# A change to a kernel

A Trainium2 kernel in raw Bass. Each change is traced through the code before it is run; then its result is given, and at the end why.

## The inputs

From the reference program:

~~~python
D_MODEL = 1024
BATCH = 1
SEQ = 2048
DEPTH = 1
DEC_BATCH = 1
DEC_SEQ = 64
PAST_LEN = 512
CHUNK = 64
QBLOCK = 128
HEAD_DIM = 64
N_HEADS = (D_MODEL // 2) // HEAD_DIM
N_KV_HEADS = 2
IDX_HEADS = 8
IDX_DIM = 32
TOPK_MAX = 256
MEM_TOKENS = 256
MEM_HEADS = 4
MEM_WIDTH = MEM_HEADS * HEAD_DIM
POOL_WIDTH = D_MODEL // 4
POOL_GROUPS = 4
POOL_WINDOWS = (2, 4, 8, 16)
POOL_HIST = 15
ATTN_WIDTH = N_HEADS * HEAD_DIM
MIX_WIDTH = POOL_WIDTH + ATTN_WIDTH + MEM_WIDTH
D_FF = 2816
CONV_W = 3
ROPE_THETA = 500000.0
ROT_DIM = HEAD_DIM // 4
IDX_ROT_DIM = IDX_DIM // 4
EPS = 1e-6
SPLITS = (POOL_WIDTH, N_HEADS * HEAD_DIM, N_KV_HEADS * HEAD_DIM, N_KV_HEADS * HEAD_DIM,
          IDX_HEADS * IDX_DIM, IDX_DIM, IDX_HEADS, MEM_WIDTH)
IN_WIDTH = sum(SPLITS)
kernel_name = "hybrid_pool_dsa_memory_streaming_step"
~~~

The reference program's inputs, by name, type and shape:

~~~text
x_prompt: float32 [1, 2048, 1024]
x_sample: float32 [1, 64, 1024]
mem_prompt: float32 [1, 256, 1024]
cache_k: float32 [1, 1, 512, 2, 64]
cache_v: float32 [1, 1, 512, 2, 64]
cache_kidx: float32 [1, 1, 512, 32]
cache_mem_k: float32 [1, 1, 256, 4, 64]
cache_mem_v: float32 [1, 1, 256, 4, 64]
state_pool: float32 [1, 1, 15, 256]
state_ffn_conv: float32 [1, 1, 2, 5632]
norm1: float32 [1, 1024]
w_in: float32 [1, 1024, 1576]
q_norm: float32 [1, 64]
k_norm: float32 [1, 64]
pool_w: float32 [1, 4, 64, 64]
pool_scale: float32 [1, 256]
mem_norm: float32 [1, 1024]
w_mem_k: float32 [1, 1024, 256]
w_mem_v: float32 [1, 1024, 256]
mem_q_norm: float32 [1, 64]
mem_k_norm: float32 [1, 64]
w_out: float32 [1, 1024, 1024]
norm2: float32 [1, 1024]
w_up: float32 [1, 1024, 5632]
conv_w: float32 [1, 3, 5632]
conv_b: float32 [1, 5632]
w_down: float32 [1, 2816, 1024]
~~~

## The kernel

This version passes the check below. Parts that the changes do not touch are left out, as marked.

~~~python
import math
import numpy as np
from contextlib import ExitStack
import concourse.bass as bass
import concourse.mybir as mybir
from concourse.alu_op_type import AluOpType as ALU
F32, F32R, I32 = mybir.dt.float32, mybir.dt.float32r, mybir.dt.int32
ACT = mybir.ActivationFunctionType
AX = mybir.AxisListType
P = 128
D, SEQ, TS, PAST = 1024, 2048, 64, 512
ROWS = SEQ + TS
KC = D // P
NB = SEQ // P
HD, NH, NKV = 64, 8, 2
GQ = NH // NKV
IH, ID = 8, 32
MT, MH = 256, 4
# ... lines 19 to 27 left out
LS = PAST + TS
# ... lines 29 to 32 left out
HALVINGS = 8
FAR = 1.0e30
NEVER = 1.0e38
RING = 3
BRACKET = 0.55
# ... lines 38 to 42 left out
    def step(self, instruction):
        instruction.then_inc(self.sem, 1)
        self.done = self.done + 1
        self.eng.wait_ge(self.sem, self.done)
RSQRT_SEED = 1597463007.0
def rsqrt(dve, st, r, v, t, signal=None):
# ... lines 49 to 52 left out
        last = dve.scalar_tensor_tensor(r, t, 1.5, r, ALU.add, ALU.mult)
# ... lines 54 to 64 left out
    def sb(self, name, shape, dt=F32):
        return self.ctx.enter_context(self.nc.sbuf_tensor(f"{self.tag}_{name}", shape, dt))
    def ps(self, name, shape, dt=F32):
        return self.ctx.enter_context(self.nc.psum_tensor(f"{self.tag}_{name}", shape, dt))
# ... lines 69 to 199 left out
                dve.tensor_copy(keep["mv"][:, 0, i, :], kv[:, i, 256:512]).then_inc(kv_out, 1)
# ... lines 201 to 219 left out
def split_rows(dve, st, out, x, n, signal=None):
    st.step(dve.tensor_copy(out[:, :, 0:n], x))
    last = dve.tensor_tensor(out[:, :, n:2 * n], x, out[:, :, 0:n].bitcast(F32), ALU.subtract)
    if signal is not None:
        last.then_inc(signal, 1)
def split_index(dve, st, out, x, key, signal=None):
    hi, lo = ((0, 2), (1, 3)) if key else ((0, 1), (2, 3))
    part = lambda n: out[:, :, ID * n:ID * n + ID]
    for n in hi:
        first = dve.tensor_copy(part(n), x)
    st.step(first)
    for n in lo:
        last = dve.tensor_tensor(part(n), x, part(hi[0]).bitcast(F32), ALU.subtract)
# ... lines 233 to 236 left out
def phase_project(nc, t, keep):
    with ExitStack() as ctx:
# ... lines 239 to 272 left out
        def pipeline(main=None, prepare=None, turn=None, finish=None, root=None, weights=None, loop=None, steps=None):
# ... lines 274 to 276 left out
            def pair(i):
# ... lines 278 to 317 left out
        def _(sp):
            def load_rows(n, u, T):
                sp.dma_start(x[0:T, u, :], xrows("x_prompt", "x_sample", "b (n p) d -> (b n) p d", n, T)).then_inc(x_loaded[u], 16)
            def load_rope(n, u, T):
                if T == P:
                    src = t["rope_table"][0:SEQ].rearrange("(n p) w -> n p w", p=P)[bass.ds(n, 1)].rearrange("n p w -> p (n w)")
                else:
                    src = t["rope_table"][PAST:LS]
# ... lines 326 to 340 left out
            ):
                sp.dma_start(dst, src, allow_slow_non_contiguous=len(dst.shape) == 2).then_inc(consts, 16)
# ... lines 343 to 385 left out
        def _(act):
            def split_weights():
                act.wait_ge(gain_loaded, 16)
                for c in range(KC):
                    act.wait_ge(w_loaded[c % RAW], 16 * (c // RAW + 1))
                    act.activation(whi[:, c, :], wraw[:, c % RAW, :], ACT.Identity, scale=gain[:, c:c + 1]).then_inc(w_hi, 1)
# ... lines 392 to 400 left out
            def scale(n, u, T, i):
# ... lines 402 to 406 left out
                for g, (a, b) in enumerate(GROUPS):
                    act.wait_ge(product, 4 * n + g + 1)
                    act.activation(pr[0:T, u, a:b], ps_g[0:T, g, 0:b - a], ACT.Identity, scale=rs[0:T, u:u + 1]).then_inc(product_read, 1)
            def place(n, u, T, i):
                act.wait_ge(turned_stored, 32 * n)
                for g in (0, 2, 4):
                    act.wait_ge(turned, N_T * n + g + 1)
                    src = ps_t[:, 0, :].rearrange("p (s n) -> p s n", n=P)[:, :, 0:T]
                    act.activation(sT[:, 4 * g:4 * g + 4, 0:T], src, ACT.Copy).then_inc(read_act, 1)
# ... lines 416 to 419 left out
        def _(pe):
# ... lines 421 to 437 left out
            def turn_stack(n, u, T, i):
# ... lines 439 to 451 left out
                first = isinstance(n, int) and n == 0
# ... lines 453 to 465 left out
        def _(dve):
# ... lines 467 to 469 left out
            def split_weights():
                for c in range(KC):
                    dve.wait_ge(w_hi, c + 1)
                    dve.scalar_tensor_tensor(wlo[:, c, :], wraw[:, c % RAW, :], gain[:, c:c + 1], whi[:, c, :].bitcast(F32),
                                             ALU.mult, ALU.subtract).then_inc(w_lo, 1)
# ... lines 475 to 489 left out
            def rotate(x1, x2, both, cos, sin, w):
                T, heads, half = x1.shape
# ... lines 492 to 495 left out
                last = dve.tensor_tensor(both, a, b, ALU.add)
                st.step(last)
            def prepare(n, u, T, i):
# ... lines 499 to 517 left out
                qi = row[:, QI0:WI0].rearrange("p (h d) -> p h d", d=ID)
                rotate(qi[:, :, 0:4], qi[:, :, 4:8], qi[:, :, 0:8], rope[0:T, u, 32:40], rope[0:T, u, 40:48], 8)
                w_at = keep["w8"][0:T, bass.ds(n, 1), :].rearrange("p n h -> p (n h)")
                dve.tensor_scalar(w_at, row[:, WI0:QM0], (IH * ID) ** -0.5, None, ALU.mult).then_inc(heads_ready, 1)
# ... lines 522 to 526 left out
            def place(n, u, T, i):
                dve.wait_ge(turned_stored, 32 * n)
                src = ps_t[:, 1, :].rearrange("p (s n) -> p s n", n=P)[:, :, 0:T]
                for g in (1, 3, 5):
                    k = min(4, NSLOT - 4 * g)
                    dve.wait_ge(turned, N_T * n + g + 1)
                    dve.tensor_copy(sT[:, 4 * g:4 * g + k, 0:T], src[:, 0:k, :]).then_inc(read_dve, 1)
# ... lines 534 to 540 left out
def segments(width):
    count = -(-width // 512)
# ... lines 543 to 547 left out
        self.n, self.sample = n, n == NB
        self.T = TS if self.sample else P
        self.S = LS if self.sample else P * (n + 1)
        self.segs = segments(self.S)
        self.tiles = [(a, min(a + P, self.S)) for a in range(0, self.S, P)]
        self.keep = TOPK_S if self.sample else (TOPK_P if self.S > TOPK_P else 0)
# ... lines 554 to 556 left out
BLOCKS = [Rows(n) for n in range(NB + 1)]
def phase_attend(nc, t, keep):
    with ExitStack() as ctx:
        m = Pool_(nc, ctx, "att")
        kT, kiT = m.sb("kT", [P, NKV, SEQ], F32R), m.sb("kiT", [P, SEQ], F32R)
        v = m.sb("v", [P, NB, NKV * HD])
        qi = m.sb("qi", [P, 2, IH, P], F32R)
        qa = m.sb("qa", [P, 2, 12, P], F32R)
        qb = m.sb("qb", [P, 2, 12, P], F32R)
        relu = m.sb("relu", [P, RING, 4, 512])
        scores, work = m.sb("scores", [P, 2, SEQ]), m.sb("work", [P, SEQ])
        mask = m.sb("mask", [P, 2, SEQ])
        probs = m.sb("probs", [P, 3, SEQ])
        pT = m.sb("pT", [P, 2, NB, P])
        top, idle = m.sb("top", [P, 8]), m.sb("idle", [P, 1])
# ... lines 572 to 581 stand in the diff
        sums, inv = m.sb("sums", [P, 2, 12]), m.sb("inv", [P, 2, 12])
# ... lines 583 to 588 stand in the diff
        raw_scores, relu_ready, paired = m.sem("raw_scores"), m.sem("relu_ready"), m.sem("paired")
        seg_kept, scores_taken, pool_steps = m.sem("seg_kept"), m.sem("scores_taken"), m.sem("pool")
        logits, masked, exp_done = m.sem("logits"), m.sem("masked"), m.sem("exp_done")
        turned, copied, pv_done, rows_ready = m.sem("turned"), [m.sem("copied0"), m.sem("copied1")], m.sem("pv_done"), m.sem("rows_ready")
        stored, dve_steps, tie_steps, general_steps = m.sem("stored"), m.sem("dve"), m.sem("ties"), m.sem("general")
        ident = keep["ident"]
        KEY_LOADS, TABLE_LOADS, Q_LOADS = 6, 3, 6
        NHEADS = NH + 1
        INDEX_LEAD = 3
# ... lines 598 to 616 left out
        def index_share(slot):
            b = ahead(BLOCKS[0], (slot + INDEX_LEAD) // NHEADS + 2)
            if b is None:
                return None, []
            total, part = IH * len(b.segs), (slot + INDEX_LEAD) % NHEADS
            return b, list(range(total * part // NHEADS, total * (part + 1) // NHEADS))
        def pick_share(slot):
            b, part = ahead(BLOCKS[0], (slot + 1) // NHEADS + 1), (slot + 1) % NHEADS
# ... lines 625 to 630 stand in the diff
            count = len(b.groups) if h < NH else 2
            for g in range(count):
                if g == 2 and exponentials:
                    exponentials()
                    exponentials = None
                if g and between:
# ... lines 637 to 640 left out
                if h == 9:
                    tiles, dst = (4, 2)[g], rowsT[:, 4 * g:4 * g + (4, 2)[g], 0:b.T]
# ... lines 643 to 645 left out
                else:
                    seq = NHEADS * b.n + h
                    if seq >= 2:
                        act.wait_ge(pv_done, seq - 1)
# ... lines 650 to 655 left out
                for w, dst, src in pieces:
                    src = src.rearrange("p (s n) -> p s n", n=P)[:, :, 0:b.T]
# ... lines 658 to 665 left out
        def _(sp):
            sT = t["sT"].rearrange("n p (s w) -> s p n w", w=P)
            for n in range(2):
                sp.dma_start(qi[:, n, :, :].bitcast(F32), t["sT"][n].rearrange("p (s w) -> p s w", w=P)[:, SLOT_QI:SLOT_QI + IH, :]).then_inc(qi_loaded[n], 16)
# ... lines 670 to 672 left out
            last = t["sT"][NB].rearrange("p (s w) -> p s w", w=P)
            sp.dma_start(keep["ksT"][:, :, PAST:LS].bitcast(F32), last[:, SLOT_K:SLOT_KI, 0:TS]).then_inc(keys_loaded, 16)
            sp.dma_start(keep["kisT"][:, PAST:LS].bitcast(F32), last[:, SLOT_KI, 0:TS]).then_inc(keys_loaded, 16)
            sp.dma_start(v[:, :, :], t["new_v_prompt"].rearrange("l b (n p) h d -> p (l b n) (h d)", p=P)).then_inc(keys_loaded, 16)
            sp.dma_start(keep["vs"][0:TS, 4, :], t["new_v_sample"].rearrange("l b s h d -> (l b s) (h d)")).then_inc(keys_loaded, 16)
            def load_index(n):
# ... lines 679 to 681 left out
                if n >= 2:
                    sp.wait_ge(raw_scores, IH * segs_before[n - 1])
                src = t["sT"][n].rearrange("p (s w) -> p s w", w=P)
                sp.dma_start(qi[:, u, :, 0:b.T].bitcast(F32), src[:, SLOT_QI:SLOT_QI + IH, 0:b.T]).then_inc(qi_loaded[u], 16)
            def load(b):
# ... lines 687 to 689 left out
                src = t["sT"][b.n].rearrange("p (s w) -> p s w", w=P)
                for a, slot, count in ((0, SLOT_Q, 8), (8, SLOT_QM, 4)):
                    sp.dma_start(qa[:, u, a:a + count, 0:b.T].bitcast(F32), src[:, slot:slot + count, 0:b.T]).then_inc(q_loaded[u], 16)
                    for lo, hi in ((0, HD), (HD, P)):
                        sp.dma_start(qb[lo:hi, u, a:a + count, 0:b.T].bitcast(F32), src[P - hi:P - lo, slot:slot + count, 0:b.T]).then_inc(q_loaded[u], 16)
            load(BLOCKS[0])
            sp.dma_start(halves[:, :], t["halves"]).then_inc(tables_loaded, 16)
            sp.dma_start(places[:, :], t["places"]).then_inc(tables_loaded, 16)
# ... lines 698 to 701 left out
            for b in BLOCKS:
                load_index(b.n + 4)
                for g in range(2):
                    e, count = bank_reads(group_index(b, 9, g))
                    sp.wait_ge(copied[e], count)
# ... lines 707 to 711 left out
        def _(pool):
            st = Steps(pool, pool_steps)
            def weigh(b, s, half):
                w = b.segs[s][1] - b.segs[s][0]
                group = 2 * (segs_before[b.n] + s) + half
                at = relu[0:b.T, group % RING, :, 0:w]
                pool.wait_ge(relu_ready, 4 * group + 4)
# ... lines 719 to 721 left out
            for b in BLOCKS:
                for s, (lo, hi) in enumerate(b.segs):
                    first_four, last_four = weigh(b, s, 0), weigh(b, s, 1)
                    pool.tensor_tensor(last_four, first_four, last_four, ALU.add).then_inc(paired, 1)
                    pool.wait_ge(paired, segs_before[b.n] + s + 1)
                    st.step(pool.tensor_tensor(last_four[:, 0:2], last_four[:, 0:2], last_four[:, 2:4], ALU.add))
                    if s == 0 and b.n >= 2:
                        pool.wait_ge(scores_taken, b.n - 1)
                    pool.tensor_tensor(scores[0:b.T, b.n % 2, lo:hi], last_four[:, 0], last_four[:, 1], ALU.add).then_inc(seg_kept, 1)
            pool.wait_ge(seg_kept, segs_before[-1])
        @block.tensor
        def _(pe):
            def index_pieces(b, numbers):
                for i in numbers:
                    if i == 0:
# ... lines 737 to 752 stand in the diff
                ins.then_inc(logits, 1)
            def segment_logits(b, h, s):
                u, T = b.n % 2, b.T
                keys = keep["ksT"] if b.sample else kT
# ... lines 757 to 765 stand in the diff
                if h == NH:
                    memory_logits(b)
                else:
                    for s in range(min(2, len(b.segs))):
                        segment_logits(b, h, s)
            def turn_group(index, pieces, T):
                e, count = bank_reads(index)
                if count > 1:
                    pe.wait_ge(copied[e], count - 1)
                for i, (src, width) in enumerate(pieces):
                    ins = pe.transpose(ps_p[0:width, e, P * i:P * i + T], src, ident[0:T, 0:T])
                ins.then_inc(turned, 1)
            def head_values(b, h, other, numbers, later):
                u, T = b.n % 2, b.T
                seq = NHEADS * b.n + h
                pe.wait_ge(exp_done, seq + 1)
                if h < NH:
                    groups, src = b.groups, probs[0:T, seq % 3, :]
                else:
                    groups = [[(P * i, P * i + P) for i in range(4 * g, 4 * g + 4)] for g in range(2)]
                    src = probs[0:T, seq % 3, :]
                def turn(g):
                    turn_group(group_index(b, h, g), [(src[:, lo:hi], hi - lo) for lo, hi in groups[g]], T)
                def multiply(g):
                    e, count = bank_reads(group_index(b, h, g))
                    pe.wait_ge(copied[e], count)
                    if g == 0 and h % GQ == 0:
                        pe.wait_ge(rows_ready, 3 * b.n + h // GQ)
# ... lines 794 to 806 stand in the diff
                    turn(g)
                for g in range(len(groups)):
                    if rest:
                        segment_logits(*rest.pop(0))
                    ins = multiply(g)
                    if g == len(groups) - 1:
                        ins.then_inc(pv_done, 1)
                    if g + 2 < len(groups):
                        turn(g + 2)
                    index_pieces(other, numbers[g:g + 1])
                for segment in rest:
                    segment_logits(*segment)
                index_pieces(other, numbers[len(groups):])
            def rows_turned(b):
                pe.wait_ge(rows_ready, 3 * b.n + 3)
# ... lines 822 to 824 left out
            for b in BLOCKS[0:2]:
                index_pieces(b, range(IH * len(b.segs)))
            pe.wait_ge(keys_loaded, 16 * KEY_LOADS)
            for slot in range(-INDEX_LEAD, 0):
                index_pieces(*index_share(slot))
            for first_heads in heads[0:2]:
                early_logits(*first_heads)
            for i, b, h, _, later in slots():
                if later:
                    early_logits(*later)
                other, numbers = index_share(i)
                index_pieces(other, numbers[0:2])
                if h == 0 and b.n:
                    rows_turned(BLOCKS[b.n - 1])
                head_values(b, h, other, numbers[2:], later)
            rows_turned(BLOCKS[NB])
        @block.scalar
        def _(act):
            def index_relu(b, pieces):
                T = b.T
                for piece in pieces:
                    i, s = IH * segs_before[b.n] + piece, piece // IH
                    lo, hi = b.segs[s]
                    group = i // 4
                    act.wait_ge(raw_scores, i + 1)
# ... lines 850 to 856 stand in the diff
                seq = NHEADS * b.n + h
                if h < NH:
                    row = probs[0:T, seq % 3, 0:b.S]
                    act.activation(row, row, ACT.Exp, bias=neg[0:T, u, h:h + 1], scale=-1.0, accum_out=sums[0:T, u, h:h + 1]).then_inc(exp_done, 1)
                    return
                for mh in range(MH):
                    row = probs[0:T, seq % 3, MT * mh:MT * mh + MT]
                    ins = act.activation(row, row, ACT.Exp, bias=neg[0:T, u, 8 + mh:9 + mh], accum_out=sums[0:T, u, 8 + mh:9 + mh])
                ins.then_inc(exp_done, 1)
            for b in BLOCKS[0:2]:
                index_relu(b, range(IH * len(b.segs)))
# ... lines 868 to 870 left out
            for i, b, h, after, _ in slots():
                if h == 0 and b.n:
                    copy_groups(act, BLOCKS[b.n - 1], 9)
                other, numbers = index_share(i)
# ... lines 875 to 880 left out
        def _(dve):
            st = Steps(dve, dve_steps)
            def pick(b, part):
                T, S = b.T, b.S
                row, at, low_work = scores[0:T, b.n % 2, 0:S], mask[0:T, b.n % 2, 0:S], work[0:T, 0:S]
                col = lambda x, i=0: x[0:T, i:i + 1]
# ... lines 887 to 889 left out
                if not b.keep:
                    if part == 0:
                        st.step(dve.memset(at, 0.0))
                        dve.memset(mask[0:CHUNK, b.n % 2, S - CHUNK:S], MASKED).then_inc(scores_taken, 1)
                        dve.wait_ge(scores_taken, b.n + 1)
                    return
                if part == 0:
# ... lines 897 to 899 left out
                    for s, (lo, hi) in enumerate(b.segs):
                        last = dve.bn_stats(stats[0:T, s, :], row[:, lo:hi])
                    st.step(last)
                    if not b.sample:
                        dve.memset(scores[0:CHUNK, b.n % 2, S - CHUNK:S], UNSEEN)
                    st.step(dve.bn_aggr(moments[0:T, :], stats[0:T, 0:len(b.segs), :].rearrange("p s n -> p (s n)")))
                    st.step(dve.tensor_scalar(col(sigma).bitcast(I32), col(moments, 1).bitcast(I32), 0.5, SQRT_SEED, ALU.mult, ALU.add))
                    st.step(dve.tensor_scalar(steps[0:T, :], halves[0:T, :], col(sigma), None, ALU.mult))
                    st.step(dve.tensor_scalar(col(mids, 1), col(quantiles, b.n), col(sigma), col(moments), ALU.mult, ALU.add))
                elif part <= HALVINGS:
                    r = part
                    st.step(dve.tensor_scalar(low_work, row, col(mids, r), None, ALU.is_gt, ALU.add, accum_out=col(counts, r)))
                    if r < HALVINGS:
                        st.step(dve.tensor_scalar(col(back), col(counts, r), b.keep - 0.5, col(steps, r - 1), ALU.is_ge, ALU.mult))
                        st.step(dve.tensor_scalar(col(mids, r + 1), col(back), col(steps, r), col(mids, r), ALU.subtract, ALU.add))
                elif part == HALVINGS + 1:
                    st.step(dve.tensor_scalar(far[0:T, :], counts[0:T, :], b.keep - 0.5, FAR, ALU.is_ge, ALU.mult))
                    st.step(dve.tensor_tensor(mids[0:T, :], mids[0:T, :], far[0:T, :], ALU.add))
                    st.step(dve.tensor_reduce(col(bound), mids[0:T, :], AX.X, ALU.min))
                    st.step(dve.tensor_scalar(low_work, row, col(bound), None, ALU.is_gt, ALU.add, accum_out=col(above)))
                elif part == HALVINGS + 2:
                    st.step(dve.scalar_tensor_tensor(low_work, low_work, -FAR, row, ALU.mult, ALU.add))
                    st.step(dve.tensor_scalar(col(place), col(above), -1.0, b.keep - 1.0, ALU.mult, ALU.add))
                elif part == HALVINGS + 3:
                    take_next(b, st, 0)
                elif part == HALVINGS + 4:
                    leave_out_rest(b, st)
                    st.step(dve.tensor_scalar(col(failed), col(place), 7.5, None, ALU.is_gt))
                else:
                    with dve.If(failed_rows(st) > 0):
                        more_places(b)
                    dve.memset(idle[:, :], 0.0).then_inc(scores_taken, 1)
                    dve.wait_ge(scores_taken, b.n + 1)
            def take_next(b, own, start):
                T, left = b.T, work[0:b.T, 0:b.S]
                own.step(dve.max(top[0:T, :], left))
                own.step(dve.tensor_scalar(beyond[0:T, :], places[0:T, start:start + 8], place[0:T, 0:1], NEVER, ALU.is_gt, ALU.mult))
                own.step(dve.tensor_tensor(wanted[0:T, :], top[0:T, :], beyond[0:T, :], ALU.subtract))
                own.step(dve.match_replace(left, wanted[0:T, :], left, -FAR))
            def leave_out_rest(b, own):
                T, S = b.T, b.S
                own.step(dve.tensor_scalar(mask[0:T, b.n % 2, 0:S], work[0:T, 0:S], -0.5 * FAR, MASKED, ALU.is_gt, ALU.mult))
                if not b.sample:
                    own.step(dve.memset(mask[0:CHUNK, b.n % 2, S - CHUNK:S], MASKED))
            def failed_rows(steps_of):
                steps_of.step(dve.transpose(failedT[:, :], failed[:, :]))
                with nc.allow_low_precision(reason="counts of rows"):
                    steps_of.step(dve.tensor_reduce(failures[:, :], failedT[:, :], AX.X, ALU.add))
                parts = [dve.value_load(failures[q:q + 1, 0:1], min_val=0, max_val=64) for q in range(0, P, 32)]
                return dve.snap(parts[0] + parts[1] + parts[2] + parts[3])
            def more_places(b, starts=(8,), more=(16, 24)):
                own = Steps(dve, tie_steps)
# ... lines 952 to 962 left out
            def take_largest(b):
                T = b.T
                row, at, cur = scores[0:T, b.n % 2, 0:b.S], mask[0:T, b.n % 2, 0:b.S], work[0:T, 0:b.S]
                own = Steps(dve, general_steps)
# ... lines 967 to 969 left out
                with dve.Fori(0, rounds) as i:
# ... lines 971 to 973 left out
                    own.step(dve.match_replace(cur, top[0:T, :], cur, TAKEN))
                own.done = 2 + 2 * rounds
                own.step(dve.tensor_scalar(at, cur, TAKEN_BELOW, MASKED, ALU.is_ge, ALU.mult))
                dve.sem_clear(general_steps)
            def mask_logits(b, h, part):
                u, T = b.n % 2, b.T
                first = logit_count(b, h, 0)
                seq = NHEADS * b.n + h
                if part == 0 and seq >= 3:
                    dve.wait_ge(turned, last_group(seq - 3) + 1)
                if h == NH:
# ... lines 985 to 994 stand in the diff
                lo, width, count = b.units[part][0][0], b.units[part][0][1] - b.units[part][0][0], len(b.units[part])
                last = part == len(b.units) - 1
# ... lines 997 to 1004 stand in the diff
                u, T = b.n % 2, b.T
                dve.wait_ge(pv_done, NHEADS * b.n + (GQ * (q + 1) if q < 2 else NHEADS))
# ... lines 1007 to 1022 stand in the diff
                mask_logits(*first_heads, 0)
            for i, b, h, _, later in slots():
                if h == 0 and b.n:
                    divide(BLOCKS[b.n - 1], 2)
                if h in (4, 8):
                    divide(b, h // GQ - 1)
                coming, parts = pick_share(i)
                if later:
                    mask_logits(*later, 0)
                for part in parts[0:1]:
# ... lines 1033 to 1039 left out
NS, SUB = 3, HALF // 3
PROMPT_1 = SEQ - HALF
EDGES = [(a, min(a + P, HALF)) for a in range(0, HALF, P)]
def first(i):
    return isinstance(i, int) and i == 0
def iterations(eng, body, count, steps=None, peel=1):
# ... lines 1046 to 1054 left out
        steps.done = start + (count - (peel - 1)) * per
def row_tiles(ch, starts):
    tiles = []
    cuts = sorted(set(starts) | ({PROMPT_1} if ch else set()) | {HALF})
    for lo, hi in zip(cuts[:-1], cuts[1:]):
        for a in range(lo, hi, P):
            w = min(P, hi - a)
            sample = ch == 1 and a >= PROMPT_1
            tiles.append((a, w, "sample" if sample else "prompt", a - PROMPT_1 if sample else HALF * ch + a))
    return tiles
def phase_mix(nc, t, ch, ident, ones, hT, nhi, nlo, raw_up, up_hi, up_lo, diag):
    with ExitStack() as ctx:
# ... lines 1067 to 1074 left out
        pair = lambda name: [m.sem(f"{name}{u}") for u in range(2)]
# ... lines 1076 to 1082 left out
        def _(sp):
# ... lines 1084 to 1097 left out
            for half in range(2):
                sp.wait_ge(w_lo[half], KC // 2 - early)
                sp.dma_start(raw_up[:, half, :, :], up_columns(t, half, 0)).then_inc(up_loaded[half], 16)
        @block.gpsimd
        def _(pool):
            st = Steps(pool, pool_steps)
            def split(hi, lo, raw, ready):
                st.step(pool.tensor_tensor(hi, raw, ones[:, 0:1].unsqueeze(1).broadcast_to([P, KC, P]), ALU.mult))
                pool.tensor_tensor(lo, raw, hi.bitcast(F32), ALU.subtract).then_inc(ready, 1)
# ... lines 1107 to 1115 left out
            for q in range(4):
                e, half = q // 2, q % 2
                pool.wait_ge(up_loaded[half], 16)
# ... lines 1119 to 1147 left out
        def _(act):
# ... lines 1149 to 1152 left out
            def keep(i):
                for u in range(2):
# ... lines 1155 to 1157 left out
                    src = ps_h[:, u, :, 0:SUB]
                    act.activation(sq[:, u, :].rearrange("p (s n) -> p s n", s=NS), src, ACT.Square)
                    act.activation(hT[:, bass.ds(2 * i + u, 1), :].rearrange("p c (s n) -> p (c s) n", s=NS), src, ACT.Copy).then_inc(kept[u], 1)
            iterations(act, keep, KC // 2)
        @block.vector
        def _(dve):
# ... lines 1164 to 1166 left out
            for k in range(KC):
                dve.wait_ge(mix_hi, k + 1)
                dve.tensor_tensor(nlo[:, k, :], nlo[:, k, :].bitcast(F32), nhi[:, k, :].bitcast(F32), ALU.subtract).then_inc(mix_lo, 1)
            def add(i):
                for u in range(2):
# ... lines 1172 to 1176 left out
                    dve.tensor_tensor(acc[:, :], acc[:, :], sq[:, u, :], ALU.add).then_inc(added[u], 1)
# ... lines 1178 to 1195 left out
def phase_feed(nc, t, ch, ident, ones, hT, nhi, nlo, raw_up, up_hi, up_lo, diag, conv, hist):
    with ExitStack() as ctx:
# ... lines 1198 to 1203 left out
        idle = m.sb("idle", [P, 2])
# ... lines 1205 to 1213 left out
        wide = ps_u[:, 1, :, :].rearrange("p s n -> p (s n)")
# ... lines 1215 to 1220 left out
        def _(sp):
            sp.dma_start(gain[:, :], t["norm2"].rearrange("l (c p) -> p (l c)", p=P), allow_slow_non_contiguous=True).then_inc(gain_loaded, 16)
            def load(it):
                if not first(it):
                    for half in range(2):
                        if not (isinstance(it, int) and it == 1):
                            sp.wait_ge(up_ready, 4 * it - 5 + half)
                        sp.dma_start(raw_up[:, half, :, :], up_columns(t, half, it)).then_inc(raw_loaded[half], 16)
# ... lines 1229 to 1247 left out
        def _(pool):
            st = Steps(pool, pool_steps)
            def split(hi, lo, raw, ready):
                st.step(pool.tensor_tensor(hi, raw, ones[:, 0:1].unsqueeze(1).broadcast_to(list(raw.shape)), ALU.mult))
                pool.tensor_tensor(lo, raw, hi.bitcast(F32), ALU.subtract).then_inc(ready, 1)
# ... lines 1253 to 1258 left out
            def body(it):
                if first(it):
                    return
                for q in range(4):
                    e, half = q // 2, q % 2
# ... lines 1264 to 1280 left out
        def _(pe):
            def unit(it, q):
                half = q % 2
# ... lines 1284 to 1330 left out
        def _(act):
            def body(it):
                act.wait_ge(tap_ready, it + 1)
                for q in range(4):
                    e, half = q // 2, q % 2
# ... lines 1336 to 1347 left out
                    act.activation(gv[:, half, :].rearrange("p (s n) -> p s n", s=NS), ps_u[:, half, :, 0:SUB], ACT.Identity,
                                   scale=taps[:, 4 + half, e:e + 1], bias=taps[:, 6 + half, e:e + 1]).then_inc(based, 1)
# ... lines 1350 to 1367 left out
        def _(dve):
# ... lines 1369 to 1372 left out
            def body(it):
                dve.tensor_copy(taps[:, :, :], conv[:, :, bass.ds(it * 2, 2)]).then_inc(tap_ready, 1)
                dve.wait_ge(tap_ready, it + 1)
                for q in range(4):
                    e, half = q // 2, q % 2
# ... lines 1378 to 1394 left out
                    if half:
# ... lines 1396 to 1399 left out
                        dve.tensor_tensor(a_lo[:, e, :], gv[:, 1, :], a_hi[:, e, :].bitcast(F32), ALU.subtract).then_inc(a_ready, 1)
                        dve.wait_ge(a_ready, 2 * it + e + 1)
            def add(it):
                for j in range(KC * NS):
# ... lines 1404 to 1406 left out
                    dve.tensor_tensor(at, at, ps_d[:, j % 2, 0:SUB], ALU.add).then_inc(partial_read[j % 2], 1)
            dve.wait_ge(gain_loaded, 16)
            dve.wait_ge(spread, 1)
            for c in range(KC):
                if c >= 2:
                    dve.wait_ge(n_lo[c % 2], c // 2)
                dve.scalar_tensor_tensor(gv[:, c % 2, :], hT[:, c, :], gain[:, c:c + 1], wide[:, 0:HALF], ALU.mult, ALU.mult).then_inc(normed, 1)
                if c % 2:
                    dve.wait_ge(n_hi, c)
                    dve.tensor_tensor(nlo[:, c - 1, :], gv[:, 0, :], nhi[:, c - 1, :].bitcast(F32), ALU.subtract).then_inc(n_lo[0], 1)
            for u in range(2):
                dve.memset(idle[:, u:u + 1], 0.0).then_inc(partial_read[u], 1)
            iterations(dve, body, NIT, steps=st)
            add(NIT - 1)
def load_conv(nc, t, ident, ones, conv, hist):
    with ExitStack() as ctx:
        m = Pool_(nc, ctx, "conv")
        FU = 2 * FT
        rows = m.sb("rows", [P, 2, P])
        before = m.sb("before", [2 * FU, P])
        ps = m.ps("ps", [P, 3, 512])
# ... lines 1428 to 1438 left out
        def _(pe):
            pe.wait_ge(loaded, 64)
            for n in range(3):
                src = before[:, :] if n == 2 else rows[0:2 * FU, n, :]
                pe.transpose(ps[:, n, 0:2 * FU], src, ident[0:2 * FU, 0:2 * FU]).then_inc(turned, 1)
        @block.vector
        def _(dve):
            dve.wait_ge(turned, 3)
            for n in range(2):
                dve.tensor_copy(conv[:, 4 * n:4 * n + 4, :].rearrange("p j f -> p (j f)"), ps[:, n, 0:2 * FU]).then_inc(done, 1)
            dve.tensor_copy(hist[1][:, :, :].rearrange("p j f -> p (j f)"), ps[:, 2, 0:2 * FU]).then_inc(done, 1)
# ... lines 1450 to 1452 left out
def store_conv(nc, t, ident, hist):
    with ExitStack() as ctx:
        m = Pool_(nc, ctx, "tail")
        FU = 2 * FT
        rows = m.sb("rows", [2 * FU, 2, P])
        ps = m.ps("ps", [2 * FU, 2, 512])
# ... lines 1459 to 1461 left out
        def _(pe):
            for n in range(2):
                pe.transpose(ps[:, n, 0:P], hist[n][:, :, :].rearrange("p j f -> p (j f)"), ident[:, :]).then_inc(turned, 1)
        @block.vector
        def _(dve):
            dve.wait_ge(turned, 2)
            dve.tensor_copy(rows[:, :, :], ps[:, :, 0:P]).then_inc(kept, 1)
# ... lines 1469 to 1482 left out
def program(nc, t):
    t["sT"] = nc.dram_tensor("scratch_sT", (NB + 1, P, NSLOT * P), F32).ap()
# ... lines 1485 to 1492 left out
                "vs": k.sb("vs", [P, 5, NKV * HD]),
                "mkT": k.sb("mkT", [P, 2, MH, MT], F32R),
                "mv": k.sb("mv", [P, 2, 2, MH * HD]),
# ... lines 1496 to 1522 left out
    lo, hi = -8.0, 8.0
    for _ in range(60):
        mid = 0.5 * (lo + hi)
        lo, hi = (mid, hi) if 0.5 * (1.0 + math.erf(mid / math.sqrt(2.0))) < share else (lo, mid)
    return lo
def constants():
# ... lines 1529 to 1531 left out
    for half in (8, 4):
# ... lines 1533 to 1537 left out
    band, first, old = [], [], []
    for w in WINDOWS:
        inside = (s <= r) & (s > r - w)
        band.append(inside / f(w) - (s == r))
        first.append(inside / np.minimum(w, r + 1).astype(f) - (s == r))
        old.append(((s - P) > r - w)[96:] / f(w))
    halves = np.broadcast_to(f(BRACKET) * f(0.5) ** np.arange(HALVINGS, dtype=f), (P, HALVINGS))
    quantiles = np.zeros((P, NB + 1), f)
    for n, b in enumerate(BLOCKS):
        for r in range(P):
            seen = b.S - CHUNK if r < CHUNK and not b.sample else b.S
            if b.keep:
                quantiles[r, n] = normal_quantile(1 - (b.keep - 4.5) / seen)
    places = np.broadcast_to(np.arange(32, dtype=f), (P, 32))
    return {"halves": halves.astype(f), "quantiles": quantiles, "places": places.astype(f), "rope_table": np.concatenate(table, 1).astype(f), "band": np.array(band, f), "band_first": np.array(first, f),
            "band_old": np.array(old, f)}
def kernel(**inputs):
    import concourse.bacc as bacc
    from concourse.bass_utils import run_bass_kernel_spmd
    nc = bacc.Bacc("TRN2", target_bir_lowering=False, num_devices=1)
    arrays, t = {}, {}
    for name, a in list(inputs.items()) + list(constants().items()):
        a = np.ascontiguousarray(a)
        arrays[f"in_{name}"] = a
        t[name] = nc.dram_tensor(f"in_{name}", a.shape, mybir.dt.from_np(a.dtype), kind="ExternalInput").ap()
# ... lines 1563 to 1567 left out
~~~

## The check

Each version is built for the chip and then run in the instruction-level simulator with its race detector on. The run must end, and the outputs must be finite and agree with the reference within bounds. A version can fail by a data race, a semaphore race, a deadlock, NaN or inf, wrong values, a read of memory that it has not written, or a refusal by the build. The simulator fills memory that was never written with NaN and refuses most reads of bytes that still belong to an earlier tile.

## Change 1, to the kernel above

~~~diff
--- before.py
+++ after.py
@@ -572,10 +572,9 @@
         mids, counts, steps = m.sb("mids", [P, HALVINGS + 1]), m.sb("counts", [P, HALVINGS + 1]), m.sb("steps", [P, HALVINGS])
         halves, places = m.sb("halves", [P, HALVINGS]), m.sb("places", [P, 32])
         wanted = m.sb("wanted", [P, 8])
-        ps_i, ps_l, ps_far = m.ps("ps_i", [P, 2, 512]), m.ps("ps_l", [P, 2, 512]), m.ps("ps_far", [P, 512])
+        ps_i, ps_l = m.ps("ps_i", [P, 512]), m.ps("ps_l", [P, 4, 512])
         stats, moments, sigma = m.sb("stats", [P, 4, 6]), m.sb("moments", [P, 2]), m.sb("sigma", [P, 1])
         quantiles, back = m.sb("quantiles", [P, NB + 1]), m.sb("back", [P, 1])
-        far, beyond = ps_far[:, 0:HALVINGS + 1], ps_far[:, 32:40]
         bound, above, place = m.sb("bound", [P, 1]), m.sb("above", [P, 1]), m.sb("place", [P, 1])
         failed, failedT, failures = m.sb("failed", [P, 32]), m.sb("failedT", [P, 32]), m.sb("failures", [P, 1], I32)
         peaks, neg = m.sb("peaks", [P, 2, 1]), m.sb("neg", [P, 2, 12])
@@ -583,6 +582,7 @@
         rows = m.sb("rows", [P, 768])
         rowsT = m.sb("rowsT", [P, 6, P])
         ps_p, ps_o = m.ps("ps_p", [P, 2, 512]), m.ps("ps_o", [P, 512])
+        far, beyond = ps_o[:, 256:256 + HALVINGS + 1], ps_o[:, 288:296]
         keys_loaded, q_loaded = m.sem("keys_loaded"), [m.sem("q_loaded0"), m.sem("q_loaded1")]
         qi_loaded, index_keys_loaded = [m.sem("qi_loaded0"), m.sem("qi_loaded1")], m.sem("index_keys_loaded")
         tables_loaded = m.sem("tables_loaded")
@@ -625,6 +625,9 @@
             return b, SPREAD[part] if b and part < len(SPREAD) else ()
         def unit_count(b, h, k):
             return units_before[b.n] + h * len(b.units) + k
+        def pair_of(b, h, k):
+            count = unit_count(b, h, k)
+            return 2 * (count % 2), count - 1
         def logit_count(b, h, s):
             return NH * segs_before[b.n] + b.n + h * len(b.segs) + s
         def copy_groups(act, b, h, between=None, exponentials=None):
@@ -737,16 +740,17 @@
                         pe.wait_ge(qi_loaded[b.n % 2], 16 * (b.n // 2 + 1))
                     lo, hi = b.segs[i // IH]
                     count = IH * segs_before[b.n] + i
-                    if count >= 2:
-                        pe.wait_ge(relu_ready, count - 1)
+                    if count:
+                        pe.wait_ge(relu_ready, count)
                     keys = keep["kisT"] if b.sample else kiT
-                    pe.matmul(ps_i[0:b.T, count % 2, 0:hi - lo], qi[:, b.n % 2, i % IH, 0:b.T], keys[:, lo:hi],
+                    pe.matmul(ps_i[0:b.T, 0:hi - lo], qi[:, b.n % 2, i % IH, 0:b.T], keys[:, lo:hi],
                               start=True, stop=True).then_inc(raw_scores, 1)
             def memory_logits(b):
                 u, T = b.n % 2, b.T
-                pe.wait_ge(masked, unit_count(b, NH, 0))
+                pair, read = pair_of(b, NH, 0)
+                pe.wait_ge(masked, read)
                 for mh in range(MH):
-                    out = ps_l[0:T, mh // 2, 256 * (mh % 2):256 * (mh % 2) + 256]
+                    out = ps_l[0:T, pair + mh // 2, 256 * (mh % 2):256 * (mh % 2) + 256]
                     keys = keep["mkT"][:, 1 if b.sample else 0, mh, :]
                     pe.matmul(out, qa[:, u, 8 + mh, 0:T], keys, start=True, stop=False)
                     ins = pe.matmul(out, qb[:, u, 8 + mh, 0:T], keys, start=False, stop=True)
@@ -757,9 +761,10 @@
                 lo, hi = b.segs[s]
                 if h == 0 and s == 0:
                     pe.wait_ge(q_loaded[u], 16 * Q_LOADS * (b.n // 2 + 1))
-                if s % 2 == 0:
-                    pe.wait_ge(masked, unit_count(b, h, s // 2))
-                out = ps_l[0:T, s % 2, 0:hi - lo]
+                pair, read = pair_of(b, h, s // 2)
+                if s % 2 == 0 and read > 0:
+                    pe.wait_ge(masked, read)
+                out = ps_l[0:T, pair + s % 2, 0:hi - lo]
                 pe.matmul(out, qa[:, u, h, 0:T], keys[:, h // GQ, lo:hi], start=True, stop=False)
                 pe.matmul(out, qb[:, u, h, 0:T], keys[:, h // GQ, lo:hi], start=False, stop=True).then_inc(logits, 1)
             def early_logits(b, h):
@@ -794,13 +799,14 @@
                     for i, (lo, hi) in enumerate(groups[g]):
                         k = 4 * g + i
                         if h < NH:
-                            values = (keep["vs"] if b.sample else v)[0:hi - lo, k, :]
+                            j = h // GQ
+                            values = (keep["vs"] if b.sample else v)[0:hi - lo, k, HD * j:HD * j + HD]
                             slot, first, last = h % GQ, k == 0, k == len(b.tiles) - 1
                         else:
                             slot, tile = k // 2, k % 2
-                            values = keep["mv"][:, 1 if b.sample else 0, tile, P * (slot // 2):P * (slot // 2) + P]
+                            values = keep["mv"][:, 1 if b.sample else 0, tile, HD * slot:HD * slot + HD]
                             first, last = tile == 0, tile == 1
-                        ins = pe.matmul(ps_o[0:T, P * slot:P * slot + P], pT[0:hi - lo, seq % 2, k, 0:T], values, start=first, stop=last)
+                        ins = pe.matmul(ps_o[0:T, HD * slot:HD * slot + HD], pT[0:hi - lo, seq % 2, k, 0:T], values, start=first, stop=last)
                     return ins
                 rest = [(*later, s) for s in range(2, len(later[0].segs))] if later and later[1] < NH else []
                 for g in range(min(2, len(groups))):
@@ -850,7 +856,7 @@
                     if i % 4 == 0 and group >= RING:
                         before = group - RING
                         act.wait_ge((paired, seg_kept)[before % 2], before // 2 + 1)
-                    act.activation(relu[0:T, group % RING, i % 4, 0:hi - lo], ps_i[0:T, i % 2, 0:hi - lo], ACT.Relu).then_inc(relu_ready, 1)
+                    act.activation(relu[0:T, group % RING, i % 4, 0:hi - lo], ps_i[0:T, 0:hi - lo], ACT.Relu).then_inc(relu_ready, 1)
             def exponentials(b, h):
                 u, T = b.n % 2, b.T
                 act.wait_ge(masked, unit_count(b, h + 1, 0) if h < NH else units_before[b.n + 1])
@@ -985,10 +991,11 @@
                     if part == 1:
                         return
                     dve.wait_ge(logits, first + 1)
+                    pair, _ = pair_of(b, NH, 0)
                     for half in range(2):
-                        dve.tensor_reduce(neg[0:T, u, 8 + 2 * half:10 + 2 * half], ps_l[0:T, half, :].rearrange("p (h n) -> p h n", n=MT), AX.X, ALU.max,
+                        dve.tensor_reduce(neg[0:T, u, 8 + 2 * half:10 + 2 * half], ps_l[0:T, pair + half, :].rearrange("p (h n) -> p h n", n=MT), AX.X, ALU.max,
                                           negate=True)
-                    dve.tensor_copy(probs[0:T, seq % 3, 0:MH * MT].rearrange("p (a n) -> p a n", a=2), ps_l[0:T, :, :]).then_inc(masked, 1)
+                    dve.tensor_copy(probs[0:T, seq % 3, 0:MH * MT].rearrange("p (a n) -> p a n", a=2), ps_l[0:T, pair:pair + 2, :]).then_inc(masked, 1)
                     return
                 if part >= len(b.units):
                     return
@@ -997,8 +1004,9 @@
                 if part:
                     dve.wait_ge(masked, unit_count(b, h, part))
                 dve.wait_ge(logits, first + 2 * part + count)
+                pair, _ = pair_of(b, h, part)
                 wide = lambda x: x[:, lo:lo + count * width].rearrange("p (s n) -> p s n", s=count)
-                dve.tensor_tensor_reduce(wide(probs[0:T, seq % 3, :]), ps_l[0:T, 0:count, 0:width], wide(mask[0:T, u, :]), -1.0,
+                dve.tensor_tensor_reduce(wide(probs[0:T, seq % 3, :]), ps_l[0:T, pair:pair + count, 0:width], wide(mask[0:T, u, :]), -1.0,
                                          peaks[0:T, seq % 2, 0:1] if part else 3.0e38, ALU.add, ALU.min,
                                          neg[0:T, u, h:h + 1] if last else peaks[0:T, seq % 2, 0:1]).then_inc(masked, 1)
             def divide(b, q):
@@ -1007,16 +1015,10 @@
                 if q == 0 and b.n:
                     dve.wait_ge(turned, groups_before[b.n])
                 st.step(dve.reciprocal(inv[0:T, u, 4 * q:4 * q + 4], sums[0:T, u, 4 * q:4 * q + 4]))
-                src = ps_o[0:T, :].rearrange("p (h d) -> p h d", d=P)
+                src = ps_o[0:T, 0:GQ * HD].rearrange("p (h d) -> p h d", d=HD)
                 dst = rows[0:T, 256 * q:256 * q + 256].rearrange("p (h d) -> p h d", d=HD)
                 scale = inv[0:T, u, 4 * q:4 * q + 4].unsqueeze(2).broadcast_to([T, 4, HD])
-                if q < 2:
-                    dve.tensor_tensor(dst, src[:, :, HD * q:HD * q + HD], scale, ALU.mult).then_inc(rows_ready, 1)
-                    return
-                for mh in range(MH):
-                    o = HD * (mh % 2)
-                    ins = dve.tensor_tensor(dst[:, mh], src[:, mh, o:o + HD], scale[:, mh], ALU.mult)
-                ins.then_inc(rows_ready, 1)
+                dve.tensor_tensor(dst, src, scale, ALU.mult).then_inc(rows_ready, 1)
             pick(BLOCKS[0], 0)
             pick(BLOCKS[1], 0)
             for first_heads in heads[0:2]:
~~~

### Trace

1. The diff in order.
 - PSUM tiles: `ps_i` goes from 2 banks to 1, `ps_l` from 2 to 4, and `ps_far` goes away.
 - `far` and `beyond` become columns 256:265 and 288:296 of `ps_o`.
 - `pair_of` is new: a bank pair of `ps_l` and a `masked` count.
 - `index_pieces`: the wait becomes `relu_ready >= count`, and the output has no bank index.
 - `memory_logits` and `segment_logits` take their bank and wait from `pair_of`.
 - `multiply`: value slices and `ps_o` slots are HD wide.
 - ACT relu reads the single `ps_i` bank.
 - DVE `mask_logits` reads `pair`.
 - `divide` reads `ps_o[0:T, 0:256]` in one instruction.

2. Banks. Before: 2+2+1+2+1 = 8. After: `ps_i` 1, `ps_l` 4, `ps_p` 2, `ps_o` 1 = 8, of 8 per partition. It fits.

3. Does `pair_of` guard `ps_l`? A unit numbered c writes pair 2*(c%2) after `masked >= c-1`. Unit c-2, the last user of that pair, raises `masked` to c-1 when its DVE read completes. For c = 0 the count is -1 and for c = 1 it is 0; `read > 0` skips both. For c = 7 the pair is 2 and the wait is 6, which unit 5 satisfies. Segment s uses bank `pair + s % 2`, and DVE reads `pair:pair + count`. In `memory_logits` the four heads fill `pair` and `pair+1`, two per bank, each finished before the next starts. Closed by `pe.wait_ge(masked, read)`.

4. Are the narrower values right? For head h, j = h // 4 picks columns HD*j of `v`, the ones the old divide chose as `src[:, :, HD * q:HD * q + HD]`. For memory, the old code took 128 columns at P*(slot//2) and then offset HD*(mh%2), which is HD*slot in total. The new slice `HD * slot` is the same. Slots cover 0:256, and `divide` reads 4 slots of 64. The order between PE and DVE stays with `pv_done` and `rows_ready`. Values agree.

5. Can a matmul damage `far`? `start=True` clears only written-bits over the bank, not data, as the Trainium skill's PSUM page states, and DVE writes ignore the bits. Matmul output stays in columns 0:256. So the bytes of `far` and `beyond` survive.

6. Is the shared bank ordered? DVE writes `far` in part 9 and `beyond` in `take_next`, during slots in which PE runs `multiply` into `ps_o`. The picks of `pick_share` lie between `mask_logits(*later, 0)` and the next slot; no printed wait ties them to `pv_done` or holds PE back until they end. The PSUM page says a TensorE write beside a VectorE access to one bank and quadrant collides even at disjoint columns. This is a possible conflict that depends on timing and on what the detector checks.

7. Does one `ps_i` bank have correct counts? Piece c waits `relu_ready >= c`, so the relu of piece c-1 is done. The ACT relu waits `raw_scores >= i + 1`. As a data hazard this closes. But PE now depends on ACT one piece back rather than two, so the order of the two queues has to be checked.

8. The slot's queue orders. PE:
 `index_pieces(other, numbers[0:2])`
 `if h == 0 and b.n: rows_turned(BLOCKS[b.n - 1])`
 `head_values(...)`
 ACT:
 `if h == 0 and b.n: copy_groups(act, BLOCKS[b.n - 1], 9)`
 `other, numbers = index_share(i)`
 and then the relus of those numbers in lines partly left out. So at h == 0 ACT first copies the transposed rows of the previous block, which PE has to transpose in `rows_turned`, after its first two pieces. Question: can PE issue both pieces before ACT's copy?

9. Block 1, h = 0, slot 9 (9 slots per block). `index_share`: (9+3)//9+2 = 3, part 3; block 3 has S = 512, one segment, total 8. The range is 8*3//9 = 2 to 8*4//9 = 3, so numbers = [2]. A single piece waits for the relu of piece 1, which belongs to slot 8 and is therefore ahead of the copy on ACT. No stall here.

10. Block 2, h = 0, slot 18. (18+3)//9+2 = 4, part 3; block 4 has S = 640, `count = -(-640 // 512)` = 2 segments, total 16. The range is 48//9 = 5 to 64//9 = 7, so numbers = [5, 6]. Blocks 0 to 3 have one segment each, so `segs_before[4]` = 4 and the global counts are 37 and 38. Piece 37 waits `relu_ready >= 37`, met by relus 0 to 36 from earlier slots. Piece 38 waits `relu_ready >= 38`, which is the relu of piece 37. Under the old `count - 1` it waited for 37 and went through.

11. Who gives the 38th increment? Only ACT's `index_relu` for number 5, which comes from `index_share(18)`, evaluated after `copy_groups(act, BLOCKS[1], 9)`. That copy passes no `between`, so no relu runs inside it. It takes `ps_p` data that `turn_group` makes in `rows_turned(BLOCKS[1])`, placed on PE after piece 38. The copy's own `turned` wait stands in left-out lines, but it has to follow those transposes. PE thus waits for ACT's relu, ACT waits for PE's transposes: a cycle. `slots()` and `ahead` are unprinted; step 9's numbering follows their printed use, `NHEADS * b.n + h`, and the call arguments.

12. Does anything break the cycle? DVE and Pool do not raise `relu_ready`. ACT handles its instructions in order. PE's reordering covers only weight loads, not a matmul past a semaphore wait. The cycle stands. Later h = 0 slots would have two or more pieces as well (block 8 ahead has 3 segments, total 24: 8 to 10).

13. Weighing. The cycle at slot 18 is met on every schedule, since it follows from program order alone. The bank sharing of step 6 could occur earlier, during the block 2 picks, but only if accesses overlap and are judged by bank. The certain fault ranks first: the forecast is that PE and ACT wait on each other for ever at block 2, head 0.

Verdict before the run: it deadlocks (chance of passing: 4 in 100).

### Result

The version failed with a data race.

~~~text
PsumBankConflict: PSUM bank conflict (core 0): PE WRITE(att_ps_o) and the earlier DVE READ(att_ps_o) both use PSUM bank 7, partitions 0-31, and nothing orders them: the earlier instruction is DVE instruction #1282 and engine PE is only synchronized with DVE instructions through #1263.
Prior Instruction I-11566 : DVE TensorTensor wait:S[att_dve]>=33 out=[dt.float32@att_mids_set:[[9, 128], [1, 9]]] in=[dt.float32@att_mids_set:[[9, 128], [1, 9]], dt.float32@att_ps_o_set+256:[[512, 128], [1, 9]]] op=AluOpType.add  update:S[att_dve]++1
Current Instruction I-3975 :  PE Matmult wait:S[att_copied1]>=8 out=[dt.float32@att_ps_o_set+192:[[512, 128], [1, 64]]] in=[dt.float32@att_v_set:[[2048, 128], [1, 64]], dt.float32@att_pT_set:[[4096, 128], [1, 128]]] start_tensor_calc=True stop_tensor_calc=False tile_size=(128, 128) tile_position=(0, 0) 
~~~

## Trying a fix

Step 6 found this: I-11566 reads `far`, `ps_o` column 256, while I-3975 writes column 192 in bank 7. Both scratch views belong in SBUF; `stats` is free after `bn_aggr`. Steps 10 and 11 found the hidden cycle, so `rows_turned` must precede the pieces.

~~~diff
--- before.py
+++ after.py
@@ -583,5 +583,6 @@
         rowsT = m.sb("rowsT", [P, 6, P])
         ps_p, ps_o = m.ps("ps_p", [P, 2, 512]), m.ps("ps_o", [P, 512])
-        far, beyond = ps_o[:, 256:256 + HALVINGS + 1], ps_o[:, 288:296]
+        spare = stats[:, :, :].rearrange("p s n -> p (s n)")
+        far, beyond = spare[:, 0:HALVINGS + 1], spare[:, 16:24]
         keys_loaded, q_loaded = m.sem("keys_loaded"), [m.sem("q_loaded0"), m.sem("q_loaded1")]
         qi_loaded, index_keys_loaded = [m.sem("qi_loaded0"), m.sem("qi_loaded1")], m.sem("index_keys_loaded")
@@ -840,7 +841,7 @@
                     early_logits(*later)
                 other, numbers = index_share(i)
-                index_pieces(other, numbers[0:2])
                 if h == 0 and b.n:
                     rows_turned(BLOCKS[b.n - 1])
+                index_pieces(other, numbers[0:2])
                 head_values(b, h, other, numbers[2:], later)
             rows_turned(BLOCKS[NB])
~~~

Picks no longer touch PSUM, and `stats` has 24 columns, enough for 0:9 and 16:24, each written before its read and ordered by DVE steps. At head 0, ACT's copy finds its transposes before PE asks for the next relu. The remaining risk is the left-out ACT order: two early pieces now need the first relu before group 0 is copied. That order is likely, so passing is favoured. Chance of passing: 77 in 100.

The patched version deadlocked.

~~~text
DeadlockException: Deadlock detected!
simulate(): machine quiescent with 10 timeline(s) still parked — deadlock:
  Core 0: PE waits for ACT, ACT waits for PE.
  The program has branches, so an instruction said to be still to come may never run.
  Core 0: PE is stuck at I-4028 (Matmult, kernel.py:747): att_relu_ready (Sem155) is 33 and must be >= 34. ACT I-9287 (Activation, kernel.py:860) would add 1, but comes 6 instructions after I-9279, where ACT is stuck; 302 more instructions would add to it.
  Core 0: ACT is stuck at I-9279 (EventSemaphore, just before kernel.py:662): att_turned (Sem163) is 19 and must be >= 20. PE I-4032 (Matmult, kernel.py:782) would add 1, but comes 3 instructions after I-4028, where PE is stuck; 384 more instructions would add to it.
[cut]
~~~

### A second try, on top of the first

The first race is gone; the patch fell short on the other fault, which is wider than head 0. In slot 16 (block 1, head 7) `index_share` gives block 4, part 1 of 16: 1 to 3, pieces 33 and 34. I-4028 is piece 34 and waits `relu_ready` >= 34, the relu of piece 33. ACT stands at `turned` >= 20: block 0 has 12 groups, so head 7 of block 1 is group 19. Its transposes follow piece 34 on PE, and the relu of piece 33 follows that copy on ACT. The change's wait `count`, for one `ps_i` bank, set this off. Only one piece may therefore precede the slot's turns. The second goes after `multiply(0)`, which proves group 0 copied; later pieces keep their places.

~~~diff
--- before.py
+++ after.py
@@ -821,8 +821,8 @@
                     if g + 2 < len(groups):
                         turn(g + 2)
-                    index_pieces(other, numbers[g:g + 1])
+                    index_pieces(other, numbers[g + 1 if g else 0:g + 2])
                 for segment in rest:
                     segment_logits(*segment)
-                index_pieces(other, numbers[len(groups):])
+                index_pieces(other, numbers[len(groups) + 1:])
             def rows_turned(b):
                 pe.wait_ge(rows_ready, 3 * b.n + 3)
@@ -843,6 +843,6 @@
                 if h == 0 and b.n:
                     rows_turned(BLOCKS[b.n - 1])
-                index_pieces(other, numbers[0:2])
-                head_values(b, h, other, numbers[2:], later)
+                index_pieces(other, numbers[0:1])
+                head_values(b, h, other, numbers[1:], later)
             rows_turned(BLOCKS[NB])
         @block.scalar
~~~

In slot 16 PE issues piece 33, the transposes and `multiply(0)`, then piece 34, so ACT can copy and raise `relu_ready` to 34. In longer heads group 2 is also turned before the second piece. The piece order and every count stay. The risk is the left-out placement of relus between copies: likely one per group, which the new order permits; a relu delayed past copy 3 would still stall. Chance of passing: 82 in 100.

The patched version passed the check.

The pass confirms that the patch cures both faults and keeps the one-bank `ps_i`; it was not run on a chip. It gives up the PSUM place of `far` and `beyond` and the second piece's early issue. The relu order was a guess at left-out lines. The first try's "must precede the pieces" is too strong: with one early piece, step 9 finds no stall. The `rows_turned` move may be added order; no run tested it alone.

## Why change 1 failed

The rule that decides the race is one bank and quadrant, not one address; it comes from the message and from the PSUM page of the Trainium skill. Before the change, `ps_far` gave `far` and `beyond` a bank that PE never wrote. On a chip an overlap raises `PSUM_COLLISION` and can give wrong data, so the kernel can be harmed there.

The second fault has its own rule. With one `ps_i` bank, a piece may stand on PE only where ACT can reach the relu of the piece before it without later PE work. Before the change, two banks and the wait `count - 1` let the slot's second piece pass on relus of earlier slots. With `count` it needs the relu of the slot's first piece, which ACT runs after its copy of group 0. The second run shows this at head 7, so the fault is not confined to head 0; that every slot with two early pieces has the same order on ACT rests on left-out lines.

The trace in hindsight. Step 6 found this pair but called it "a possible conflict that depends on timing", and step 13 ranked it below the cycle. The detector asks for an ordering, not for an overlap in time, and step 6 had already noted that no printed wait ties the picks to PE. So the report was due once both accesses ran. Step 13 granted that the sharing could occur earlier, but did not compare slots: block 2's pick falls in slots 8 to 15, by `pick_share`, before slot 18. That comparison was available from the printed lines.

Steps 10 and 11 recount the numbers correctly, but a cycle of the same kind comes sooner. The second run stopped in slot 16, which already has two pieces, with `rows_turned` moved ahead. Step 9 checked slot 9, and step 10 went straight to slot 18. Listing the piece counts of the slots between them would have shown slot 16; the place of its relus on ACT stands in left-out lines, so only the run settled it. Step 13's sentence that the cycle at slot 18 "is met on every schedule" is therefore false: PE cannot get past slot 16 to reach it. The patched version puts the second piece behind `multiply(0)` and passed. Step 5's statement about data bytes holds but does not touch bank access.

To carry over. When scratch for VectorE moves into a PSUM bank that TensorE writes, look for a semaphore that orders every pair of accesses by bank and quadrant, even at disjoint columns. If none exists, compare the slot of the first such pair with the slot of any deadlock before ranking them. When a buffer loses a bank, recheck every slot in which its producer runs ahead, not only the first one that looks special.
